# A change to a kernel

A Trainium2 kernel in Tile for eight cores. Each change is traced through the code before it is run; then its result is given, and at the end why.

## The inputs

From the reference program:

~~~python
D_MODEL = 1024
BATCH = 1
SEQ = 512
DEPTH = 2
HEAD_DIM = 64
N_HEADS = D_MODEL // HEAD_DIM
D_MIX = N_HEADS * HEAD_DIM
GLA_HEADS = N_HEADS // 4
NSA_HEADS = N_HEADS // 2
NSA_KV_HEADS = NSA_HEADS // 4
RET_HEADS = N_HEADS - GLA_HEADS - NSA_HEADS
GLA_W = GLA_HEADS * HEAD_DIM
NSA_W = NSA_HEADS * HEAD_DIM
NSA_KV_W = NSA_KV_HEADS * HEAD_DIM
RET_W = RET_HEADS * HEAD_DIM
GLA_LOWRANK = 16
GLA_TAU = 16.0
CHUNK = 64
CMP_LEN = 32
CMP_STRIDE = 16
CMP_HIDDEN = 128
SLC_LEN = 64
SLC_TOPK = 16
WINDOW = 512
Q_BLOCK = 128
ROPE_THETA = 10000.0
D_FF = 2816
FFN_HALF = 0.5
NORM_EPS = 1e-6
NEG_INF = -1e30
FORCED_SCORE = 1e4
N_ADA = 9
IN_SIZES = (GLA_W, GLA_W, GLA_W, GLA_W, GLA_LOWRANK,
            NSA_W, NSA_KV_W, NSA_KV_W, NSA_KV_W, NSA_KV_W, NSA_KV_W, NSA_KV_W, 3 * NSA_HEADS,
            RET_W, RET_W, RET_W, RET_W)
IN_W = sum(IN_SIZES)
IN_SPLITS = tuple(int(s) for s in np.cumsum(IN_SIZES)[:-1])
kernel_name = 'hybrid_gla_nsa_retnet_macaron_adaln'
def setup_float32(seed: int = 0) -> dict:
    key = jax.random.key(0)
    ks = jax.random.split(key, 23)
    f32 = jnp.float32
    def nrm(k, shape, scale):
        return jax.random.normal(k, shape, f32) * scale
    L, D = DEPTH, D_MODEL
    cmp_in = CMP_LEN * HEAD_DIM
    return {
        'x': nrm(ks[0], (BATCH, SEQ, D), 1.0),
        'c': nrm(ks[1], (BATCH, D), 1.0),
        'w_ada': nrm(ks[2], (L, D, N_ADA * D), 0.5 * D ** -0.5),
        'b_ada': nrm(ks[3], (L, N_ADA * D), 0.02),
        'norm_g': 1.0 + nrm(ks[4], (L, 3, D), 0.05),
        'ffn1_in': nrm(ks[5], (L, D, 2 * D_FF), D ** -0.5),
        'ffn1_out': nrm(ks[6], (L, D_FF, D), D_FF ** -0.5),
        'w_in': nrm(ks[7], (L, D, IN_W), D ** -0.5),
        'gla_a2': nrm(ks[8], (L, GLA_LOWRANK, GLA_W), GLA_LOWRANK ** -0.5),
        'gla_a_bias': nrm(ks[9], (L, GLA_W), 0.1),
        'gla_norm_g': 1.0 + nrm(ks[10], (L, HEAD_DIM), 0.05),
        'nsa_pe_k': nrm(ks[11], (L, CMP_LEN, HEAD_DIM), 0.1),
        'nsa_pe_v': nrm(ks[12], (L, CMP_LEN, HEAD_DIM), 0.1),
        'nsa_w1_k': nrm(ks[13], (L, cmp_in, CMP_HIDDEN), cmp_in ** -0.5),
        'nsa_w2_k': nrm(ks[14], (L, CMP_HIDDEN, HEAD_DIM), CMP_HIDDEN ** -0.5),
        'nsa_w1_v': nrm(ks[15], (L, cmp_in, CMP_HIDDEN), cmp_in ** -0.5),
        'nsa_w2_v': nrm(ks[16], (L, CMP_HIDDEN, HEAD_DIM), CMP_HIDDEN ** -0.5),
        'nsa_gate_bias': nrm(ks[17], (L, 3 * NSA_HEADS), 0.1),
        'ret_norm_g': 1.0 + nrm(ks[18], (L, HEAD_DIM), 0.05),
        'w_out': nrm(ks[19], (L, D_MIX, D), D_MIX ** -0.5),
        'ffn2_in': nrm(ks[20], (L, D, 2 * D_FF), D ** -0.5),
        'ffn2_out': nrm(ks[21], (L, D_FF, D), D_FF ** -0.5),
        'final_norm_g': 1.0 + nrm(ks[22], (D,), 0.05),
    }
def setup_float32(seed=0):
    import zlib
    import numpy as np
    out = dict(_drawn_inputs(seed))
    spreads = {}
    factors = {'gla_a_bias': 8.0,
     'gla_norm_g': 7.096,
     'nsa_pe_k': 8.0,
     'nsa_pe_v': 6.659,
     'nsa_w1_k': 3.261,
     'nsa_w2_k': 3.159,
     'nsa_gate_bias': 8.0,
     'ret_norm_g': 7.678}
    for name, (base, spread) in spreads.items():
        noise = np.random.default_rng([zlib.crc32(name.encode()), seed]).standard_normal(out[name].shape)
        drawn = base * np.exp(spread * noise) if base else spread * noise
        out[name] = jnp.asarray(drawn.astype(out[name].dtype))
    for name, factor in factors.items():
        out[name] = (out[name] * factor).astype(out[name].dtype)
    return out
def setup_inputs():
    return {k: jnp.asarray(v).astype(jnp.bfloat16) for k, v in setup_float32(0).items()}
~~~

## The kernel

This version passes the check below.

~~~python
import math
import numpy as np
import ml_dtypes
import concourse.tile as tile
from concourse import bass, mybir
BF = mybir.dt.bfloat16
F32 = mybir.dt.float32
ACT = mybir.ActivationFunctionType
ALU = mybir.AluOpType
AX = mybir.AxisListType.X
G8 = [list(range(8))]
PSUM = bass.MemoryType.PSUM
L, D, T = 2, 1024, 512
DFF = 2816
FS = DFF // 8
NP = 2
TP = T // NP
TO = TP // 8
NQ = TP // 128
NCH = TP // 64
NEG = -1e30
PACE = 400.0
DEPTH_Q = 3
EPS = 1e-6
AXES = ("core_a", "core_b", "hbm")
def input_shard_spec():
    return {
        "w_ada": (None, AXES, None),
        "c": (None, AXES),
        "ffn1_out": (None, AXES, None),
        "ffn2_out": (None, AXES, None),
    }
def _consts():
    bf = ml_dtypes.bfloat16
    c = {}
    c["ident"] = np.eye(128, dtype=np.float32).astype(bf)
    pm = np.zeros((128, 128), np.float32)
    for b in (0, 64):
        for i in range(64):
            pm[b + (i + 32) % 64, b + i] = 1.0
    c["perm"] = pm.astype(bf)
    half = 32
    inv = (10000.0 ** (-np.arange(half, dtype=np.float32) / half)).astype(np.float32)
    ang = np.arange(T, dtype=np.float32)[None, :] * inv[:, None]
    cos, sin = np.cos(ang), np.sin(ang)
    c64 = np.concatenate([cos, cos], 0)
    s64 = np.concatenate([-sin, sin], 0)
    one, zero = np.ones_like(c64), np.zeros_like(s64)
    c["cos"] = np.stack([np.concatenate([c64, one]), np.concatenate([c64, c64])]).astype(bf)
    c["sin"] = np.stack([np.concatenate([s64, zero]), np.concatenate([s64, s64])]).astype(bf)
    q = np.arange(128)
    causal = np.where(q[None, :] <= q[:, None], 0.0, NEG).astype(np.float32)
    c["causal"] = causal.astype(bf)
    t = np.arange(T)
    n = np.arange(32)
    valid = (16 * n[None, :] + 31 <= t[:, None]) & (n[None, :] < 31)
    v = valid.reshape(4, 128, 32).transpose(1, 0, 2)
    c["validc"] = v.astype(np.float32).astype(bf)
    c["maskc"] = np.where(v, 0.0, NEG).astype(np.float32).astype(bf)
    m2 = (q[:, None] <= q[None, :]) & (q[:, None] // 64 == q[None, :] // 64)
    c["mask2"] = m2.astype(np.float32).astype(bf)
    seg = np.ones((128, TP), np.float32)
    seg[:, ::64] = 0.0
    c["seg"] = seg
    vec = np.zeros((8, 128, 5), np.float32)
    for r in range(8):
        gla = r < 4
        vec[r, :, 0] = 1.0 / 16 if gla else 0.0
        vec[r, :, 1] = 0.0 if gla else 1.0 / 64
        vec[r, :, 2] = 0.0 if gla else np.log1p(-(2.0 ** (-5.0 - (r - 4))))
        vec[r, :, 3] = 1.0 if gla else 0.0
        vec[r, :, 4] = 0.0 if gla else 1.0
    c["vec"] = vec
    return c
def kernel(tc, ins, outs):
    nc = tc.nc
    V, S, GP, PE, SP = nc.vector, nc.scalar, nc.gpsimd, nc.tensor, nc.sync
    out = outs[0].rearrange("b t d -> (b t) d")
    x_in = ins["x"].rearrange("b t d -> (b t) d")
    LO, HI = slice(0, 64), slice(64, 128)
    from contextlib import ExitStack
    cn = {k: nc.inline_tensor(v, name="cst_" + k) for k, v in _consts().items()}
    with ExitStack() as es:
        E = es.enter_context
        cp = E(tc.sbuf_pool(name="const", bufs=1))
        wp = E(tc.sbuf_pool(name="wts", bufs=2))
        ap = E(tc.sbuf_pool(name="acts", bufs=2))
        pp = E(tc.sbuf_pool(name="pers", bufs=1))
        fm = E(tc.tile_pool(name="fm", bufs=2, space=PSUM))
        mm = E(tc.tile_pool(name="mm", bufs=2, space=PSUM))
        tpp = E(tc.tile_pool(name="tp", bufs=2, space=PSUM))
        acp = E(tc.tile_pool(name="ac", bufs=2, space=PSUM))
        last = [None]
        DEP = mybir.DependencyInfo(mybir.DependencyClass.Sync, mybir.DependencyReason.DATA)
        pe_ns = [0.0]
        def mmul(out_, **k):
            last[0] = PE.matmul(out_, **k)
            n = 1
            for d_ in out_.shape[1:]:
                n *= d_
            pe_ns[0] += max(25.0, n * 0.52)
            if pe_ns[0] > PACE and pacing[0]:
                pe_ns[0] = 0.0
                held = last[0]
                pump()
                last[0] = held
            return last[0]
        K = tc.keep_in_program_order
        loads = []
        pacing = [False]
        issued = []
        later = []
        def pump(n=1):
            for _ in range(n):
                run_later()
                if not loads:
                    return
                f = loads.pop(0)
                i = f()
                if len(issued) >= DEPTH_Q:
                    tc.add_manual_dep(i.ins, issued[-DEPTH_Q].ins.name, DEP, reason="bounded loads in flight")
                if not f.small:
                    issued.append(i)
                if f.after is not None:
                    later.append([3, f.tag, f.after])
        def run_later(tag=None):
            if not pacing[0]:
                return
            for e in later:
                e[0] -= 1
            while later and (later[0][0] <= 0 or any(e[1] == tag for e in later)):
                later.pop(0)[2]()
        def flush(tag):
            while any(f.tag == tag for f in loads):
                pump()
        def queue(tag, out_fn, src, after=None, small=False):
            def f():
                return SP.dma_start(out=out_fn(), in_=src)
            f.tag = tag
            f.after = after
            f.small = small
            loads.append(f)
        def psfm(shape):
            return fm.tile(shape, F32, name="psfm", tag="fm")
        def psmm(shape, dt=F32):
            return mm.tile(shape, dt, name="psmm", tag="mm")
        def pstp(shape, dt=BF):
            return tpp.tile(shape, dt, name="pstp", tag="tp")
        def psac(shape, dt=F32):
            return acp.tile(shape, dt, name="psac", tag="ac")
        def ctile(name, shape, dt, src, eng=None):
            t = cp.tile(shape, dt, name=name)
            (eng or SP).dma_start(out=t[:], in_=src)
            return t
        S.preload_act_table_set("natural_log_exp_and_others")
        ada0 = wp.tile([128, 2048], BF, name="ada0", tag="ada0", bufs=1)
        SP.dma_start(out=ada0[:], in_=ins["w_ada"][0, :, 0:2048])
        ccol = ctile("ccol", [128, 1], BF, ins["c"][0].unsqueeze(1), S)
        vs1 = cp.tile([128, 128], BF, name="vs1")
        vs2 = cp.tile([72, 128], BF, name="vs2")
        ba = ins["b_ada"].rearrange("l (r q) -> l r q", q=128)
        ident = ctile("ident", [128, 128], BF, cn["ident"][:, :], S)
        S.dma_start(out=vs1[0:72, :], in_=ba[0])
        S.dma_start(out=vs1[72:120, :], in_=ins["norm_g"].rearrange("l s (k q) -> (l s k) q", q=128))
        S.dma_start(out=vs1[120:128, :], in_=ins["final_norm_g"].rearrange("(k q) -> k q", q=128))
        S.dma_start(out=vs2[:, :], in_=ba[1])
        pid = SP.partition_id()
        grp = SP.snap(pid // 4)
        hh = SP.snap(pid % 4)
        gp_hh = GP.snap(GP.partition_id() % 4)
        dv_grp = V.snap(V.partition_id() // 4)
        xraw = []
        for p in range(NP):
            xr_ = ap.tile([TO, 1024], BF, name="xraw", tag="fs")
            SP.dma_start(out=xr_[:], in_=x_in[bass.ds(pid * TO + p * TP, TO), :])
            xraw.append(xr_)
        ADA = [(0, 0, 16), (0, 16, 72), (1, 0, 72)]
        wada = {}
        def load_ada(i):
            l, a, b = ADA[i]
            for s0 in range(a, b, 9):
                s1 = min(b, s0 + 9)
                def alloc(i=i, s0=s0, s1=s1):
                    t = wp.tile([128, 9 * 128], BF, name="wada", tag="wada", bufs=4)
                    wada[(i, s0)] = t
                    return t[:, 0:(s1 - s0) * 128]
                queue(("ada", i), alloc, ins["w_ada"][l, :, s0 * 128:s1 * 128], lambda i=i, s0=s0: ada_piece(i, s0))
        wada[(0, 0)] = ada0
        wada[(0, 9)] = ada0[:, 9 * 128:]
        win, wout = {}, {}
        def load_ffn(l, w):
            nm = ("ffn1", "ffn2")[w]
            src = ins[nm + "_in"][l].rearrange("(k p) n -> p k n", p=128)
            def win_alloc(h, k):
                if (l, w) not in win:
                    win[(l, w)] = wp.tile([128, 8, 2 * FS], BF, name="win", tag="win")
                return win[(l, w)][:, k:k + 2, h * FS:(h + 1) * FS]
            def wout_alloc(i, n):
                if (l, w) not in wout:
                    wout[(l, w)] = wp.tile([128, 3, 1024], BF, name="wout", tag="wout")
                return wout[(l, w)][0:n, i, :]
            tag = ("ffn", l, w)
            for h in range(2):
                for k in (0, 2, 4, 6):
                    queue(tag, lambda h=h, k=k: win_alloc(h, k), src[:, k:k + 2, bass.ds(pid * FS + h * DFF, FS)])
            for i, n in enumerate((128, 128, 96)):
                queue(tag, lambda i=i, n=n: wout_alloc(i, n), ins[nm + "_out"][l, i * 128:i * 128 + n, :])
        load_ffn(0, 0)
        pump(99)
        load_ada(1)
        pump(4)
        mw = {}
        def load_mix(l):
            src = ins["w_in"][l].rearrange("(k p) n -> p k n", p=128)
            lin = grp * 2344 + hh * 64
            tiles = {}
            mw[l] = tiles
            spec = {"wf": ([128, 8, 464], 2), "wv": ([128, 8, 259], 2), "w1": ([128, 8, 128], 2), "w2": ([128, 2, 64], 2),
                    "wo": ([128, 8, 1024], 1), "pe": ([8, 128], 2), "a2": ([16, 64], 2), "sv": ([128, 1], 2),
                    "gb": ([128, 3], 2), "ngr": ([128, 2, 64], 2)}
            def t(nm):
                if nm not in tiles:
                    tiles[nm] = wp.tile(spec[nm][0], BF, name=nm, tag=nm, bufs=spec[nm][1])
                return tiles[nm]
            def q(nm, view, s_):
                queue(("mix", l), lambda: view(t(nm)), s_, small=nm not in ("wf", "wv", "w1", "wo"))
            fc = [(1040 + pid * 64), lin, 1808 + grp * 64, lin + 256, 1552 + grp * 64, 1680 + grp * 64, 2064 + grp * 64]
            q("wf", lambda x: x[:, :, 448:464], src[:, :, 1024:1040])
            for i, c0 in enumerate(fc):
                q("wf", lambda x, i=i: x[:, :, i * 64:(i + 1) * 64], src[:, :, bass.ds(c0, 64)])
            for i, c0 in enumerate([1936 + grp * 64, 2192 + grp * 64, lin + 512, lin + 768]):
                q("wv", lambda x, i=i: x[:, :, i * 64:(i + 1) * 64], src[:, :, bass.ds(c0, 64)])
            q("wv", lambda x: x[:, :, 256:259], src[:, :, bass.ds(2320 + pid * 3, 3)])
            q("pe", lambda x: x[:, 0:64], ins["nsa_pe_k"][l, bass.ds(hh * 8, 8), :])
            q("pe", lambda x: x[:, 64:128], ins["nsa_pe_v"][l, bass.ds(hh * 8, 8), :])
            q("a2", lambda x: x[:], ins["gla_a2"][l][:, bass.ds(hh * 64, 64)])
            q("sv", lambda x: x[HI, 0:1], ins["gla_a_bias"][l, bass.ds(hh * 64, 64)].unsqueeze(1))
            q("ngr", lambda x: x[:, 0, :], ins["gla_norm_g"][l].partition_broadcast(128))
            q("ngr", lambda x: x[:, 1, :], ins["ret_norm_g"][l].partition_broadcast(128))
            q("gb", lambda x: x[:], ins["nsa_gate_bias"][l, bass.ds(pid * 3, 3)].partition_broadcast(128))
            q("w2", lambda x: x[:, 0, :], ins["nsa_w2_k"][l])
            q("w2", lambda x: x[:, 1, :], ins["nsa_w2_v"][l])
            for nm, r in (("nsa_w1_k", LO), ("nsa_w1_v", HI)):
                q("w1", lambda x, r=r: x[r], ins[nm][l, bass.ds(hh * 512, 512), :].rearrange("(l d) n -> d l n", d=64))
            w_out = ins["w_out"][l]
            for h in range(4):
                q("wo", lambda x, h=h: x[LO, 2 * h:2 * h + 2], w_out[256 + 128 * h:384 + 128 * h].rearrange("(r d) n -> d r n", d=64))
            for h in range(4):
                r0 = 128 * h if h < 2 else 768 + 128 * (h - 2)
                q("wo", lambda x, h=h: x[HI, 2 * h:2 * h + 2], w_out[r0:r0 + 128].rearrange("(r d) n -> d r n", d=64))
        def sigmoid(dst, src):
            S.activation(dst, src, ACT.Exp, scale=-1.0)
            S.activation(dst, dst, ACT.Ln, bias=1.0)
            S.activation(dst, dst, ACT.Exp, scale=-1.0)
        ones = cp.tile([128, 128], BF, name="ones")
        early = cp.tile([128, 8], F32, name="early")
        early2 = cp.tile([128, 8], F32, name="early2")
        V.memset(early[:], 0.0)
        GP.memset(early2[:], 0.0)
        V.tensor_copy(early[:, 0:1], early[:, bass.ds(dv_grp * 4, 1)])
        GP.tensor_copy(early2[:, 0:1], early2[:, bass.ds(gp_hh, 1)])
        epsc = cp.tile([128, 1], F32, name="epsc")
        V.memset(epsc[:], EPS)
        V.memset(ones[:], 1.0 / 1024)
        csil = cp.tile([128, 2], F32, name="csil")
        sigmoid(csil[:, 0:1], ccol[:])
        cs = cp.tile([128, 1], BF, name="cs")
        V.tensor_tensor(cs[:], csil[:, 0:1], ccol[:], op=ALU.mult)
        vsT = cp.tile([128, 200], F32, name="vsT")
        pt = pstp([128, 200])
        PE.transpose(pt[:, 0:128], vs1[:], ident[:])
        PE.transpose(pt[:, 128:200], vs2[:], ident[0:72, 0:72])
        V.tensor_copy(vsT[:], pt[:])
        bcol = {0: 0, 1: 128}
        gnorm = lambda l, s: vsT[:, 72 + l * 24 + s * 8: 72 + l * 24 + s * 8 + 8]
        fing = vsT[:, 120:128]
        mod = [cp.tile([128, 72], F32, name=f"mod{l}") for l in range(L)]
        Am = [cp.tile([128, 3, 8], F32, name=f"Am{l}") for l in range(L)]
        Gm = [cp.tile([128, 3, 8], F32, name=f"Gm{l}") for l in range(L)]
        snds = {}
        def ada_piece(i, s0):
            l, a, b = ADA[i]
            if i not in snds:
                snds[i] = cp.tile([128, b - a], F32, name=f"adas{i}")
            s1 = min(b, s0 + 9)
            ps = psac([128, 9])
            t = wada[(i, s0)]
            for j in range(s0, s1):
                mi = PE.matmul(ps[:, j - s0:j - s0 + 1], lhsT=t[:, (j - s0) * 128:(j - s0 + 1) * 128], rhs=cs[:], start=True, stop=True)
                if i and j == s0:
                    K(mi)
            cpi = V.tensor_copy(snds[i][:, s0 - a:s1 - a], ps[:, 0:s1 - s0])
            if i:
                K(cpi)
        def emit_ada(i):
            l, a, b = ADA[i]
            n = b - a
            if i == 0:
                for s0 in range(a, b, 9):
                    ada_piece(i, s0)
            flush(("ada", i))
            run_later(("ada", i))
            snd = snds[i]
            rcv = ap.tile([128, 8, 72], F32, name="adar", tag="adar", bufs=1)[:, :, 0:n]
            with tc.collective(replica_groups=G8, shared_outs=[rcv], sems=1, stream="ada") as cc:
                inc = cc.remote_dma_broadcast_einops(rcv, snd[:], remote_sem=cc.sems[0], repeat="R p f -> S p R f")
                cc.wait_inc(cc.sems[0], inc, acquire=[rcv])
            m = mod[l]
            V.tensor_reduce(m[:, a:b], rcv.rearrange("p r j -> p j r"), axis=AX, op=ALU.add)
            V.tensor_tensor(m[:, a:b], m[:, a:b], vsT[:, bcol[l] + a:bcol[l] + b], op=ALU.add)
            for s in range(3):
                if a <= (3 * s + 1) * 8 < b:
                    V.scalar_tensor_tensor(Am[l][:, s, :], m[:, (3 * s + 1) * 8:(3 * s + 2) * 8], 1.0, gnorm(l, s),
                                           op0=ALU.add, op1=ALU.mult)
                if a <= (3 * s + 2) * 8 < b:
                    V.tensor_scalar(Gm[l][:, s, :], m[:, (3 * s + 2) * 8:(3 * s + 3) * 8], 1.0 if s == 1 else 0.5,
                                    None, op0=ALU.mult)
        shift = lambda l, s: mod[l][:, 3 * s * 8:3 * s * 8 + 8]
        xres = []
        for p in range(NP):
            xt = cp.tile([128, 8, TO], F32, name=f"xres{p}")
            pt = pstp([128, 8, TO])
            for k in range(8):
                PE.transpose(pt[:, k, :], xraw[p][:, k * 128:(k + 1) * 128], ident[0:TO, 0:TO])
            V.tensor_copy(xt[:], pt[:])
            xres.append(xt)
        emit_ada(0)
        bc = lambda a: a.unsqueeze(2).to_broadcast([128, 8, TO])
        bk = lambda a: a.unsqueeze(1).to_broadcast([128, 8, TO])
        def rsqrt(v, shape, nm, scale=1.0):
            y = ap.tile(shape, F32, name=nm, tag=nm)
            S.activation(y[:], v, ACT.Ln, bias=epsc[:], scale=scale)
            S.activation(y[:], y[:], ACT.Exp, scale=-0.5)
            return y
        def rstd_of(p):
            sq = ap.tile([128, 8, TO], BF, name="sq", tag="sq")
            S.activation(sq[:], xres[p][:], ACT.Square)
            ps = psac([128, TO])
            for k in range(8):
                mmul(ps[:], lhsT=ones[:], rhs=sq[:, k, :], start=k == 0, stop=k == 7)
            return rsqrt(ps[:], [128, TO], "rs_")
        def norm(l, s, p):
            xa = ap.tile([128, 8, TO], F32, name="xa", tag="xa")
            GP.tensor_tensor(xa[:], xres[p][:], bc(Am[l][:, s, :]), op=ALU.mult)
            r = rstd_of(p)
            V.tensor_tensor(xa[:], xa[:], bk(r[:]), op=ALU.mult)
            hs = ap.tile([128, 8, TO], BF, name="hs", tag="hs")
            V.tensor_tensor(hs[:], xa[:], bc(shift(l, s)), op=ALU.add)
            hg = ap.tile([128, 8, TP], BF, name=f"hg{p}", tag=f"hg{p}", bufs=1)
            with tc.collective(replica_groups=G8, shared_outs=[hg[:]], sems=1, stream=f"p{p}") as cc:
                inc = cc.remote_dma_broadcast_einops(hg[:], hs[:], remote_sem=cc.sems[0], repeat="R p k t -> S p k (R t)")
                cc.wait_inc(cc.sems[0], inc, acquire=[hg[:]])
            return hg
        v3 = lambda a: a.rearrange("p (r t) -> p r t", t=TO)
        def ffn(l, w, p, hg, mid=None):
            s = 2 * w
            wi, wo = win[(l, w)], wout[(l, w)]
            act = ap.tile([128, 3, TP], BF, name="act", tag=f"act{p}")
            for i, n in enumerate((128, 128, 96)):
                ps = psfm([128, 2, TP])
                for h in range(2):
                    for k in range(8):
                        c0 = h * FS + i * 128
                        mmul(ps[0:n, h, :], lhsT=wi[:, k, c0:c0 + n], rhs=hg[:, k, :], start=k == 0, stop=k == 7)
                th = ap.tile([128, TP], F32, name="th", tag="th")
                sigmoid(th[0:n], ps[0:n, 0, :])
                V.tensor_tensor(th[0:n], th[0:n], ps[0:n, 0, :], op=ALU.mult)
                V.tensor_tensor(act[0:n, i, :], th[0:n], ps[0:n, 1, :], op=ALU.mult)
            if mid is not None:
                mid()
            yss = [ap.tile([128, 8, 4, TO], BF, name="ys", tag=f"ys{h}") for h in range(2)]
            yrs = [ap.tile([128, 8, 4, TO], BF, name="yr", tag=f"yr{h}") for h in range(2)]
            fl = lambda a: a.rearrange("p r j t -> p r (j t)")
            with tc.collective(replica_groups=G8, shared_outs=[y[:] for y in yrs], sems=2, stream=f"p{p}") as cc:
                incs = []
                for h in range(2):
                    for j2 in range(2):
                        ps = psfm([128, 2, TP])
                        for j in range(2):
                            mt = h * 4 + j2 * 2 + j
                            for i, n in enumerate((128, 128, 96)):
                                mmul(ps[:, j, :], lhsT=wo[0:n, i, mt * 128:(mt + 1) * 128], rhs=act[0:n, i, :], start=i == 0, stop=i == 2)
                        S.copy(yss[h][:, :, j2 * 2:j2 * 2 + 2, :], ps[:].rearrange("p j (r t) -> p r j t", t=TO))
                    incs.append(cc.remote_dma_broadcast_einops(fl(yrs[h][:]), fl(yss[h][:]), remote_sem=cc.sems[h], rearrange="R p S f -> S p R f"))
                for h in range(2):
                    cc.wait_inc(cc.sems[h], incs[h], acquire=[yrs[h][:]])
            for h in range(2):
                pa = psac([128, 4, TO])
                for r in range(8):
                    mmul(pa[:], lhsT=ident[:], rhs=yrs[h][:, r, :, :], start=r == 0, stop=r == 7)
                update(l, s, p, pa, h * 4, 4)
        def update(l, s, p, ps, m0, n):
            u = ap.tile([128, 8, TO], F32, name="upd", tag="upd")
            V.tensor_tensor(u[:, 0:n, :], ps[:], Gm[l][:, s, m0:m0 + n].unsqueeze(2).to_broadcast([128, n, TO]), op=ALU.mult)
            V.tensor_tensor(xres[p][:, m0:m0 + n, :], xres[p][:, m0:m0 + n, :], u[:, 0:n, :], op=ALU.add)
        mc = {}
        def load_consts():
            def q(k, shape, dt, src):
                mc[k] = cp.tile(shape, dt, name=k)
                queue(("mix", 0), lambda: mc[k][:], src, small=True)
            for k in ("perm", "causal", "mask2"):
                q(k, [128, 128], BF, cn[k][:, :])
            for k in ("maskc", "validc"):
                q(k, [128, 4, 32], BF, cn[k][:, :, :])
            q("cos", [128, T], BF, cn["cos"][bass.ds(grp, 1), :, :].rearrange("o p t -> (o p) t"))
            q("sin", [128, T], BF, cn["sin"][bass.ds(grp, 1), :, :].rearrange("o p t -> (o p) t"))
            q("seg", [128, TP], F32, cn["seg"][:, :])
            q("vec", [128, 5], F32, cn["vec"][bass.ds(pid, 1), :, :].rearrange("o p t -> (o p) t"))
        mst = {}
        def mix_setup(l):
            wf, wv, w1, w2, wo, pe, a2, sv, gb, ngr = (mw[l][k] for k in ("wf", "wv", "w1", "w2", "wo", "pe", "a2", "sv", "gb", "ngr"))
            d = {}
            pt = pstp([128, 8])
            K(PE.transpose(pt[:], pe[:], ident[0:8, 0:8]))
            d["peT"] = pp.tile([128, 8], BF, name="peT")
            V.tensor_copy(d["peT"][:], pt[:])
            ng = pp.tile([128, 64], F32, name="ng")
            K(V.tensor_scalar(ng[:], ngr[:, 0, :], mc["vec"][:, 3:4], None, op0=ALU.mult))
            V.scalar_tensor_tensor(ng[:], ngr[:, 1, :], mc["vec"][:, 4:5], ng[:], op0=ALU.mult, op1=ALU.add)
            d["ng"] = ng
            ab = pp.tile([128, 1], F32, name="ab")
            K(V.tensor_copy(ab[HI], sv[HI, 0:1]))
            d["ab"] = ab
            d["ksl"] = pp.tile([128, T], BF, name="ksl")
            d["kw"] = pp.tile([64, T], BF, name="kw")
            d["kvc"] = pp.tile([128, T + 32], BF, name="kvc")
            d["kvg"] = pp.tile([128, 8, 32], BF, name="kvg")
            d["vall"] = pp.tile([128, 4, 192], BF, name="vall")
            d["sh"] = pp.tile([128, 2, 32], BF, name="sh")
            d["kcT"] = pp.tile([64, 32], BF, name="kcT")
            d["St"] = pp.tile([128, 9, 64], F32, name="St")
            V.memset(d["St"][HI, 0, :], 0.0)
            mst[l] = d
        def mix(l, p, hg):
            wf, wv, w1, w2, wo, pe, a2, sv, gb, ngr = (mw[l][k] for k in ("wf", "wv", "w1", "w2", "wo", "pe", "a2", "sv", "gb", "ngr"))
            d = mst[l]
            sl = slice(p * TP, (p + 1) * TP)
            ksl, kw, kvc, kvg, vall, sh, kcT, St = (d[k] for k in ("ksl", "kw", "kvc", "kvg", "vall", "sh", "kcT", "St"))
            def proj(c0, n):
                ps = psmm([128, TP])
                for k in range(8):
                    mmul(ps[0:n, :], lhsT=wf[:, k, c0:c0 + n], rhs=hg[:, k, :], start=k == 0, stop=k == 7)
                return ps
            def rot(raw, dst, rows):
                pr = psmm([128, TP])
                mmul(pr[rows], lhsT=mc["perm"][rows, rows], rhs=raw[rows, :], start=True, stop=True)
                t1 = ap.tile([128, TP], BF, name="t1", tag="t1")
                GP.tensor_tensor(t1[rows], raw[rows], mc["cos"][rows, sl], op=ALU.mult)
                t2 = ap.tile([128, TP], BF, name="t2", tag="t2")
                V.tensor_tensor(t2[rows], pr[rows], mc["sin"][rows, sl], op=ALU.mult)
                V.tensor_tensor(dst, t1[rows], t2[rows], op=ALU.add)
            ALLR = slice(0, 128)
            n0 = 0 if p == 0 else (p * TP) // 16 - 1
            n1 = ((p + 1) * TP) // 16 - 1
            NN, NC = n1 - n0, n1
            lr_ps = proj(448, 16)
            lrs = ap.tile([16, TP], BF, name="lrs", tag="lrs")
            S.copy(lrs[:], lr_ps[0:16])
            p3 = proj(256, 128)
            V.tensor_copy(kvc[:, sl], p3[:])
            zp = psmm([128, TP])
            mmul(zp[HI, :], lhsT=a2[:], rhs=lrs[:], start=True, stop=True)
            ft = lambda nm: ap.tile([128, TP], F32, name=nm, tag=nm)
            c64 = lambda a: a.rearrange("p (c i) -> p c i", i=64)
            mn, ab = ft("mn"), ft("abz")
            V.tensor_scalar(mn[HI], zp[HI], d["ab"][HI], 0.0, op0=ALU.add, op1=ALU.min)
            S.activation(ab[HI], zp[HI], ACT.Abs, bias=d["ab"][HI])
            S.activation(ab[HI], ab[HI], ACT.Exp, scale=-1.0)
            S.activation(ab[HI], ab[HI], ACT.Ln, bias=1.0)
            V.tensor_tensor(mn[HI], mn[HI], ab[HI], op=ALU.subtract)
            V.tensor_scalar(mn[HI], mn[HI], mc["vec"][HI, 0:1], mc["vec"][HI, 2:3], op0=ALU.mult, op1=ALU.add)
            bb = ft("bb")
            V.tensor_tensor_scan(bb[HI], mc["seg"][HI], mn[HI], 0.0, op0=ALU.mult, op1=ALU.add)
            kvw = kvc[:, bass.ds(gp_hh * 8 + 16 * n0, 16 * NN)].rearrange("p (n j) -> p j n", j=16)[:, 0:8, :]
            GP.tensor_tensor(kvg[:, :, n0:n1], kvw, d["peT"][:].unsqueeze(2).to_broadcast([128, 8, NN]), op=ALU.add)
            csd = ap.tile([128, 2 * NN], F32, name="csd", tag="csd")
            for a, rows in ((0, LO), (1, HI)):
                ph = psac([128, NN])
                for i in range(8):
                    mmul(ph[:], lhsT=w1[rows, i, :], rhs=kvg[rows, i, n0:n1], start=i == 0, stop=i == 7)
                V.tensor_copy(csd[:, a * NN:(a + 1) * NN], ph[:])
            crv = ap.tile([128, 8, 2 * NN], F32, name="crv", tag="crv")
            with tc.collective(replica_groups=G8, shared_outs=[crv[:]], sems=1, stream="c") as cc:
                inc = cc.remote_dma_broadcast_einops(crv[:], csd[:], remote_sem=cc.sems[0], repeat="R p f -> S p R f")
                cc.wait_inc(cc.sems[0], inc, acquire=[crv[:]])
            p0 = proj(0, 128)
            raw0 = ap.tile([128, TP], BF, name="raw0", tag="raw0")
            S.activation(raw0[:], p0[:], ACT.Copy, scale=0.125)
            p1 = proj(128, 128)
            raw1 = ap.tile([128, TP], BF, name="raw1", tag="raw1")
            V.tensor_copy(raw1[:], p1[:])
            p2 = proj(384, 64)
            raw2 = ap.tile([64, TP], BF, name="raw2", tag="raw2")
            S.copy(raw2[:], p2[0:64])
            gl = ap.tile([128, NQ, 67], F32, name="gl", tag="gl")
            sg = ap.tile([128, NQ, 67], F32, name="sg", tag="sg")
            for b in range(NQ):
                pv = psmm([128, 259])
                for k in range(8):
                    mmul(pv[:], lhsT=hg[:, k, b * 128:(b + 1) * 128], rhs=wv[:, k, :], start=k == 0, stop=k == 7)
                S.copy(vall[:, p * NQ + b, :], pv[:, 0:192])
                S.copy(gl[:, b, 0:64], pv[:, 192:256])
                V.tensor_tensor(gl[:, b, 64:67], pv[:, 256:259], gb[:], op=ALU.add)
            sigmoid(sg[:], gl[:])
            GP.tensor_tensor(sg[:, :, 0:64], sg[:, :, 0:64], d["ng"][:].unsqueeze(1).to_broadcast([128, NQ, 64]), op=ALU.mult)
            GP.tensor_tensor(sg[:, :, 0:64], sg[:, :, 0:64], gl[:, :, 0:64], op=ALU.mult)
            rot0 = ap.tile([128, TP], BF, name="rot0", tag="rot0")
            rot(raw0, rot0[:], ALLR)
            rot(raw1, ksl[:, sl], ALLR)
            rot(raw2, kw[:, sl], LO)
            Eb = ap.tile([128, TP], BF, name="Eb", tag="Eb")
            Ei = ap.tile([128, TP], BF, name="Ei", tag="Ei")
            El = ap.tile([128, NCH], F32, name="El", tag="El")
            S.activation(Eb[HI], bb[HI], ACT.Exp)
            S.activation(Ei[HI], bb[HI], ACT.Exp, scale=-1.0)
            S.activation(El[HI].unsqueeze(2), c64(bb[HI, :])[:, :, 63:64], ACT.Exp)
            bt = lambda nm: ap.tile([128, TP], BF, name=nm, tag=nm)
            qd, kd, kd2 = bt("qd"), bt("kd"), bt("kd2")
            V.tensor_tensor(qd[HI], rot0[HI], Eb[HI], op=ALU.mult)
            V.tensor_tensor(kd[HI], ksl[HI, sl], Ei[HI], op=ALU.mult)
            GP.tensor_tensor(c64(kd2[HI, :]), c64(kd[HI, :]), El[HI].unsqueeze(2).to_broadcast([64, NCH, 64]), op=ALU.mult)
            pk = pstp([128, NQ, 64])
            for b in range(NQ):
                PE.transpose(pk[:, b, :], kd2[HI, b * 128:(b + 1) * 128], ident[HI, HI])
            k2T = ap.tile([128, NQ, 64], BF, name="k2T", tag="k2T")
            S.copy(k2T[:], pk[:])
            pat = psmm([128, TP])
            for b in range(NQ):
                bs = slice(b * 128, (b + 1) * 128)
                mmul(pat[:, bs], lhsT=kd[HI, bs], rhs=qd[HI, bs], start=True, stop=True)
            at = bt("at")
            V.tensor_tensor(at[:].rearrange("p (b i) -> p b i", i=128), pat[:].rearrange("p (b i) -> p b i", i=128),
                            mc["mask2"][:].unsqueeze(1).to_broadcast([128, NQ, 128]), op=ALU.mult)
            pkv = [psac([128, NQ, 64]) for _ in range(2)]
            for c in range(NCH):
                rows = slice((c % 2) * 64, (c % 2) * 64 + 64)
                mmul(pkv[c % 2][HI, c // 2, :], lhsT=k2T[rows, c // 2, :], rhs=vall[rows, p * NQ + c // 2, 128:192],
                          start=True, stop=True)
            c0 = p * NCH
            for c in range(NCH):
                V.scalar_tensor_tensor(St[HI, c0 + c + 1, :], St[HI, c0 + c, :], El[HI, c:c + 1],
                                       pkv[c % 2][HI, c // 2, :], op0=ALU.mult, op1=ALU.add)
            Sb = ap.tile([128, NCH, 64], BF, name="Sb", tag="Sb")
            S.copy(Sb[HI], St[HI, c0:c0 + NCH, :])
            po = psmm([128, NQ, 64])
            for b in range(NQ):
                bs = slice(b * 128, (b + 1) * 128)
                mmul(po[:, b, :], lhsT=at[:, bs], rhs=vall[:, p * NQ + b, 128:192], start=True, stop=False)
                for c in (2 * b, 2 * b + 1):
                    rw = slice((c % 2) * 64, (c % 2) * 64 + 64)
                    mmul(po[rw, b, :], lhsT=qd[HI, c * 64:(c + 1) * 64], rhs=Sb[HI, c, :], start=False, stop=True)
            mean = ap.tile([128, NQ], F32, name="mean", tag="mean")
            V.tensor_reduce(mean[:], po[:], axis=AX, op=ALU.add)
            V.tensor_scalar(mean[:], mean[:], mc["vec"][:, 1:2], None, op0=ALU.mult)
            oc = ap.tile([128, NQ, 64], F32, name="oc", tag="oc")
            b3 = lambda a: a.unsqueeze(2).to_broadcast([128, NQ, 64])
            V.tensor_tensor(oc[:], po[:], b3(mean[:]), op=ALU.subtract)
            sqo = ap.tile([128, NQ, 64], F32, name="sqo", tag="sqo")
            S.activation(sqo[:], oc[:], ACT.Square)
            var = ap.tile([128, NQ], F32, name="varo", tag="varo")
            V.tensor_reduce(var[:], sqo[:], axis=AX, op=ALU.add)
            rso = rsqrt(var[:], [128, NQ], "ro_", scale=1.0 / 64)
            V.tensor_tensor(oc[:], oc[:], b3(rso[:]), op=ALU.mult)
            ocat = ap.tile([128, NQ, 128], BF, name="ocat", tag="ocat")
            V.tensor_tensor(ocat[:, :, 64:128], oc[:], sg[:, :, 0:64], op=ALU.mult)
            omix = ap.tile([128, TP], BF, name="omix", tag="omix")
            hsum = ap.tile([128, 2 * NN], F32, name="hsum", tag="hsum")
            V.tensor_reduce(hsum[:], crv[:, bass.ds(dv_grp * 4, 4), :].rearrange("p r f -> p f r"), axis=AX, op=ALU.add)
            th = ap.tile([128, 2 * NN], F32, name="thc", tag="thc")
            sigmoid(th[:], hsum[:])
            V.tensor_tensor(sh[:, :, n0:n1], th[:].rearrange("p (a n) -> p a n", a=2), hsum[:].rearrange("p (a n) -> p a n", a=2), op=ALU.mult)
            pk_ = psac([64, NN])
            mmul(pk_[:], lhsT=w2[:, 0, :], rhs=sh[:, 0, n0:n1], start=True, stop=True)
            S.copy(kcT[:, n0:n1], pk_[:])
            pv_ = psac([32, 64])
            mmul(pv_[0:NC], lhsT=sh[:, 1, 0:NC], rhs=w2[:, 1, :], start=True, stop=True)
            vcs = ap.tile([32, 64], BF, name="vcs", tag="vcs")
            S.copy(vcs[0:NC], pv_[0:NC])
            psc = psac([128, NQ, 32])
            for b in range(NQ):
                bs = slice(b * 128, (b + 1) * 128)
                mmul(psc[:, b, 0:NC], lhsT=raw0[LO, bs], rhs=kcT[:, 0:NC], start=True, stop=False)
                mmul(psc[:, b, 0:NC], lhsT=ident[:], rhs=mc["maskc"][:, p * NQ + b, 0:NC], start=False, stop=True)
            sums = ap.tile([128, NQ, 3], F32, name="sums", tag="sums")
            mxc = ap.tile([128, NQ], F32, name="mxc", tag="mxc")
            V.tensor_reduce(mxc[:], psc[:, :, 0:NC], axis=AX, op=ALU.max)
            dc = ap.tile([128, NQ, 32], F32, name="dc", tag="dc")
            V.tensor_tensor(dc[:, :, 0:NC], psc[:, :, 0:NC], mxc[:].unsqueeze(2).to_broadcast([128, NQ, NC]), op=ALU.subtract)
            S.activation(dc[:, :, 0:NC], dc[:, :, 0:NC], ACT.Exp)
            ec = ap.tile([128, NQ, 32], BF, name="ec", tag="ec")
            V.tensor_tensor(ec[:, :, 0:NC], dc[:, :, 0:NC], mc["validc"][:, p * NQ:(p + 1) * NQ, 0:NC], op=ALU.mult)
            V.tensor_reduce(mxc[:], ec[:, :, 0:NC], axis=AX, op=ALU.add)
            V.tensor_scalar(sums[:, :, 0], mxc[:], 1e-30, None, op0=ALU.max)
            pct = pstp([32, NQ, 128])
            for b in range(NQ):
                PE.transpose(pct[0:NC, b, :], ec[:, b, 0:NC], ident[:])
            ecT = ap.tile([32, NQ, 128], BF, name="ecT", tag="ecT")
            S.copy(ecT[0:NC], pct[0:NC])
            for b in range(NQ):
                gq = p * NQ + b
                bs = slice(b * 128, (b + 1) * 128)
                nk = gq + 1
                pT = ap.tile([128, 2, 512], BF, name="pT", tag="pT")
                for a, kk in ((0, ksl), (1, kw)):
                    ps = psmm([128, 512])
                    if gq:
                        mmul(ps[:, 0:gq * 128], lhsT=rot0[LO, bs], rhs=kk[LO, 0:gq * 128], start=True, stop=True)
                    mmul(ps[:, gq * 128:nk * 128], lhsT=rot0[LO, bs], rhs=kk[LO, gq * 128:nk * 128], start=True, stop=False)
                    mmul(ps[:, gq * 128:nk * 128], lhsT=ident[:], rhs=mc["causal"][:], start=False, stop=True)
                    nm = ap.tile([128, 1], F32, name="nm", tag="nm", bufs=4)
                    V.tensor_reduce(nm[:], ps[:, 0:nk * 128], axis=AX, op=ALU.max, negate=True)
                    pr = ap.tile([128, 512], BF, name="pr", tag="pr")
                    S.activation(pr[:, 0:nk * 128], ps[:, 0:nk * 128], ACT.Exp, bias=nm[:], accum_out=sums[:, b, 1 + a:2 + a])
                    ptp = pstp([128, 512])
                    for k in range(nk):
                        ks_ = slice(k * 128, (k + 1) * 128)
                        PE.transpose(ptp[:, ks_], pr[:, ks_], ident[:])
                    V.tensor_copy(pT[:, a, 0:nk * 128], ptp[:, 0:nk * 128])
                po3 = psac([128, 3, 64])
                mmul(po3[:, 0, :], lhsT=ecT[0:NC, b, :], rhs=vcs[0:NC], start=True, stop=True)
                for a in range(2):
                    for k in range(nk):
                        mmul(po3[:, 1 + a, :], lhsT=pT[:, a, k * 128:(k + 1) * 128], rhs=vall[:, k, a * 64:(a + 1) * 64],
                                  start=k == 0, stop=k == nk - 1)
                cf = ap.tile([128, 3], F32, name="cf", tag="cf")
                V.reciprocal(cf[:], sums[:, b, :])
                V.tensor_tensor(cf[:], sg[:, b, 64:67], cf[:], op=ALU.mult)
                o3 = ap.tile([128, 3, 64], F32, name="o3", tag="o3")
                V.tensor_tensor(o3[:], po3[:], cf[:].unsqueeze(2).to_broadcast([128, 3, 64]), op=ALU.mult)
                with nc.allow_low_precision("sum of three gated branches"):
                    V.tensor_reduce(ocat[:, b, 0:64], o3[:].rearrange("p c d -> p d c"), axis=AX, op=ALU.add)
                ptn = pstp([128, 128])
                PE.transpose(ptn[:], ocat[:, b, :], ident[:])
                S.copy(omix[:, bs], ptn[:])
            orx = ap.tile([128, 8, TO], BF, name="orx", tag="orx")
            with tc.collective(replica_groups=G8, shared_outs=[orx[:]], sems=1, stream=f"p{p}") as cc:
                inc = cc.remote_dma_broadcast_einops(orx[:], v3(omix[:]), remote_sem=cc.sems[0], rearrange="R p S f -> S p R f")
                cc.wait_inc(cc.sems[0], inc, acquire=[orx[:]])
            py = psac([128, 8, TO])
            for mt in range(8):
                for r in range(8):
                    mmul(py[:, mt, :], lhsT=wo[:, r, mt * 128:(mt + 1) * 128], rhs=orx[:, r, :], start=r == 0, stop=r == 7)
            update(l, 1, p, py, 0, 8)
        def final(p):
            xf = ap.tile([128, 8, TO], F32, name="xf", tag="xa")
            GP.tensor_tensor(xf[:], xres[p][:], bc(fing), op=ALU.mult)
            r = rstd_of(p)
            xb = ap.tile([128, 8, TO], BF, name="xb", tag="hs")
            V.tensor_tensor(xb[:], xf[:], bk(r[:]), op=ALU.mult)
            pt = pstp([TO, 1024])
            for k in range(8):
                PE.transpose(pt[:, k * 128:(k + 1) * 128], xb[:, k, :], ident[:])
            fs = ap.tile([TO, 1024], BF, name="fs", tag="fs")
            V.tensor_copy(fs[:], pt[:])
            fg = wp.tile([TO, 8, 1024], BF, name="fg", tag="wo", bufs=1)
            with tc.collective(replica_groups=G8, shared_outs=[fg[:]], sems=1, stream=f"p{p}") as cc:
                inc = cc.remote_dma_broadcast_einops(fg[:], fs[:], remote_sem=cc.sems[0], repeat="R p f -> S p R f")
                cc.wait_inc(cc.sems[0], inc, acquire=[fg[:]])
            SP.dma_start(out=out[p * TP:(p + 1) * TP, :].rearrange("(r t) d -> t r d", t=TO), in_=fg[:])
        hg = [None] * NP
        load_consts()
        load_mix(0)
        load_ffn(0, 1)
        A, B = 0, 1
        hg[A] = norm(0, 0, A)
        hg[B] = norm(0, 0, B)
        pacing[0] = True
        ffn(0, 0, A, hg[A], mid=lambda: emit_ada(1))
        flush(("mix", 0))
        for l in range(L):
            mix_setup(l)
            hg[A] = norm(l, 1, A)
            mix(l, A, hg[A])
            ffn(l, 0, B, hg[B])
            flush(("ffn", l, 1))
            if l == 0:
                load_ffn(1, 0)
            hg[A] = norm(l, 2, A)
            hg[B] = norm(l, 1, B)
            if l == 0:
                load_ada(2)
            mix(l, B, hg[B])
            if l == 0:
                load_mix(1)
            ffn(l, 1, A, hg[A])
            if l == 0:
                emit_ada(2)
            if l + 1 < L:
                flush(("ffn", l + 1, 0))
                hg[A] = norm(l + 1, 0, A)
            else:
                final(A)
            hg[B] = norm(l, 2, B)
            if l + 1 < L:
                ffn(l + 1, 0, A, hg[A])
                flush(("mix", l + 1))
            ffn(l, 1, B, hg[B])
            if l + 1 < L:
                load_ffn(l + 1, 1)
                hg[B] = norm(l + 1, 0, B)
        final(B)
~~~

## The check

Each version is built for the chip and then run in the instruction-level simulator with its race detector on. The run must end, and the outputs must be finite and agree with the reference within bounds. A version can fail by a data race, a semaphore race, a deadlock, NaN or inf, wrong values, a read of memory that it has not written, or a refusal by the build. The simulator fills memory that was never written with NaN and refuses most reads of bytes that still belong to an earlier tile. Tile gives a tile its slot at its first write; tiles of one tag take their slots in the order in which the code first writes them, while other ready work may be reordered; a deadlock over slots is found when the kernel is built.

## Change 1, to the kernel above

~~~diff
--- before.py
+++ after.py
@@ -90,6 +90,7 @@
         mm = E(tc.tile_pool(name="mm", bufs=2, space=PSUM))
         tpp = E(tc.tile_pool(name="tp", bufs=2, space=PSUM))
         acp = E(tc.tile_pool(name="ac", bufs=2, space=PSUM))
+        exp_ = E(tc.tile_pool(name="ex", bufs=2, space=PSUM))
         last = [None]
         DEP = mybir.DependencyInfo(mybir.DependencyClass.Sync, mybir.DependencyReason.DATA)
         pe_ns = [0.0]
@@ -146,6 +147,15 @@
             return mm.tile(shape, dt, name="psmm", tag="mm")
         def pstp(shape, dt=BF):
             return tpp.tile(shape, dt, name="pstp", tag="tp")
+        def psex(shape, dt=F32):
+            return exp_.tile(shape, dt, name="psex", tag="ex")
+        marks = {}
+        ORDER = mybir.DependencyInfo(mybir.DependencyClass.NoSync, mybir.DependencyReason.DATA)
+        def mark(key):
+            marks[key] = last[0]
+        def order(first, key):
+            if key in marks:
+                tc.add_manual_dep(first.ins, marks[key].ins.name, ORDER, reason="issue order")
         def psac(shape, dt=F32):
             return acp.tile(shape, dt, name="psac", tag="ac")
         def ctile(name, shape, dt, src, eng=None):
@@ -335,7 +345,7 @@
         def rstd_of(p):
             sq = ap.tile([128, 8, TO], BF, name="sq", tag="sq")
             S.activation(sq[:], xres[p][:], ACT.Square)
-            ps = psac([128, TO])
+            ps = psex([128, TO])
             for k in range(8):
                 mmul(ps[:], lhsT=ones[:], rhs=sq[:, k, :], start=k == 0, stop=k == 7)
             return rsqrt(ps[:], [128, TO], "rs_")
@@ -343,6 +353,7 @@
             xa = ap.tile([128, 8, TO], F32, name="xa", tag="xa")
             GP.tensor_tensor(xa[:], xres[p][:], bc(Am[l][:, s, :]), op=ALU.mult)
             r = rstd_of(p)
+            mark(("var", l, s, p))
             V.tensor_tensor(xa[:], xa[:], bk(r[:]), op=ALU.mult)
             hs = ap.tile([128, 8, TO], BF, name="hs", tag="hs")
             V.tensor_tensor(hs[:], xa[:], bc(shift(l, s)), op=ALU.add)
@@ -352,7 +363,7 @@
                 cc.wait_inc(cc.sems[0], inc, acquire=[hg[:]])
             return hg
         v3 = lambda a: a.rearrange("p (r t) -> p r t", t=TO)
-        def ffn(l, w, p, hg, mid=None):
+        def ffn(l, w, p, hg, mid=None, behind={}):
             s = 2 * w
             wi, wo = win[(l, w)], wout[(l, w)]
             act = ap.tile([128, 3, TP], BF, name="act", tag=f"act{p}")
@@ -361,7 +372,9 @@
                 for h in range(2):
                     for k in range(8):
                         c0 = h * FS + i * 128
-                        mmul(ps[0:n, h, :], lhsT=wi[:, k, c0:c0 + n], rhs=hg[:, k, :], start=k == 0, stop=k == 7)
+                        mi = mmul(ps[0:n, h, :], lhsT=wi[:, k, c0:c0 + n], rhs=hg[:, k, :], start=k == 0, stop=k == 7)
+                        if h == 0 and k == 0:
+                            order(mi, behind.get(f"g{i}"))
                 th = ap.tile([128, TP], F32, name="th", tag="th")
                 sigmoid(th[0:n], ps[0:n, 0, :])
                 V.tensor_tensor(th[0:n], th[0:n], ps[0:n, 0, :], op=ALU.mult)
@@ -379,16 +392,19 @@
                         for j in range(2):
                             mt = h * 4 + j2 * 2 + j
                             for i, n in enumerate((128, 128, 96)):
-                                mmul(ps[:, j, :], lhsT=wo[0:n, i, mt * 128:(mt + 1) * 128], rhs=act[0:n, i, :], start=i == 0, stop=i == 2)
+                                mi = mmul(ps[:, j, :], lhsT=wo[0:n, i, mt * 128:(mt + 1) * 128], rhs=act[0:n, i, :], start=i == 0, stop=i == 2)
+                                if i == j == j2 == 0:
+                                    order(mi, behind.get(f"o{h}"))
                         S.copy(yss[h][:, :, j2 * 2:j2 * 2 + 2, :], ps[:].rearrange("p j (r t) -> p r j t", t=TO))
                     incs.append(cc.remote_dma_broadcast_einops(fl(yrs[h][:]), fl(yss[h][:]), remote_sem=cc.sems[h], rearrange="R p S f -> S p R f"))
                 for h in range(2):
                     cc.wait_inc(cc.sems[h], incs[h], acquire=[yrs[h][:]])
             for h in range(2):
-                pa = psac([128, 4, TO])
+                pa = psex([128, 4, TO])
                 for r in range(8):
                     mmul(pa[:], lhsT=ident[:], rhs=yrs[h][:, r, :, :], start=r == 0, stop=r == 7)
                 update(l, s, p, pa, h * 4, 4)
+            mark(("sum", l, s, p))
         def update(l, s, p, ps, m0, n):
             u = ap.tile([128, 8, TO], F32, name="upd", tag="upd")
             V.tensor_tensor(u[:, 0:n, :], ps[:], Gm[l][:, s, m0:m0 + n].unsqueeze(2).to_broadcast([128, n, TO]), op=ALU.mult)
@@ -671,7 +687,7 @@
             mix_setup(l)
             hg[A] = norm(l, 1, A)
             mix(l, A, hg[A])
-            ffn(l, 0, B, hg[B])
+            ffn(l, 0, B, hg[B], behind={"g2": ("sum", 0, 0, A), "o0": ("var", 0, 1, A)} if l == 0 else {})
             flush(("ffn", l, 1))
             if l == 0:
                 load_ffn(1, 0)
@@ -694,7 +710,7 @@
             if l + 1 < L:
                 ffn(l + 1, 0, A, hg[A])
                 flush(("mix", l + 1))
-            ffn(l, 1, B, hg[B])
+            ffn(l, 1, B, hg[B], behind={"o0": ("sum", l + 1, 0, A), "o1": ("var", l + 1, 1, A)})
             if l + 1 < L:
                 load_ffn(l + 1, 1)
                 hg[B] = norm(l + 1, 0, B)
~~~

### Trace

1. The hunks, in order.
 - Pools: adds `exp_ = E(tc.tile_pool(name="ex", bufs=2, space=PSUM))`, a fifth PSUM pool in the same `ExitStack`.
 - Helpers: adds `psex` (tag "ex", default F32), a dictionary `marks`, a NoSync dependency `ORDER`, and `mark` and `order`.
 - `rstd_of`: the variance accumulator moves from tag "ac" to tag "ex", shape `[128, TO]`.
 - `norm`: records `("var", l, s, p)` after `rstd_of`.
 - `ffn` signature: gains `behind={}`.
 - `ffn` first projection: keeps the matmul in `mi` and may add an edge under `g{i}`.
 - `ffn` second projection: the same under `o{h}`.
 - `ffn` tail: `pa` moves from "ac" to "ex", shape `[128, 4, TO]`; records `("sum", l, s, p)`.
 - Main loop: two `ffn` calls for half B receive `behind` keys.

2. Constants first. `T = 512`, `NP = 2`, so `TP = 256`, `TO = 32`, `NQ = 2`, `NCH = 4`. A PSUM partition has 16 KiB in 8 banks of 2 KiB, as the Trainium skill's PSUM page gives.

3. PSUM space, pool by pool. Each pool has one tag, and tiles of one tag share `bufs` slots sized to the largest tile.
 - "fm": `psfm([128, 2, TP])` in F32 is 2·256·4 = 2048 bytes, one bank; two slots, 2 banks.
 - "mm": the largest is `psmm([128, 512])` in F32, 2048 bytes; two slots, 2 banks.
 - "tp": the largest is `pstp([TO, 1024])` in BF, 1024·2 = 2048 bytes; two slots, 2 banks.
 - "ac": the largest is `py = psac([128, 8, TO])` in F32, 8·32·4 = 1024 bytes. A PSUM slot is padded to one bank, so 2048; two slots, 2 banks.
 - Sum before the change: 8 banks, 16384 bytes per partition. It is exactly full, which agrees with the earlier version building.

4. The new pool. "ex" holds `[128, TO]` F32, 32·4 = 128 bytes, and `[128, 4, TO]` F32, 4·32·4 = 512 bytes. Padded to a bank, a slot is 2048 bytes; two slots are 2 banks. The new sum is 10 banks, 20480 bytes, against 8 banks and 16384 bytes.

5. Does some pool shrink or close to make room? No hunk edits the lines `fm`, `mm`, `tpp` or `acp`; each still has `bufs=2`. All five are entered through `E = es.enter_context`, so all stay open until the end of the `with ExitStack() as es` block, which covers the whole kernel. No lifetime ends early enough to lend its banks to "ex".

6. Could the small tiles of "ac" and "ex" be packed into shared banks? Unpadded the bytes would be 4096 + 4096 + 4096 + 2048 + 1024 = 15360, which is below 16384. The padding is therefore what decides. The slot rule pads every PSUM tile to one bank, and two live tiles never share a bank; the Trainium skill's PSUM page gives the hardware reason, since two engines in one bank and quadrant at once raise a collision. Under that rule packing is not available, and 10 banks do not fit in 8. The pool cannot be placed, which is a failure while building.

7. Does moving users out of "ac" reduce what "ac" reserves? Its remaining users include `py`, `psc`, `po3`, `ph`, `pkv` and `ada_piece`'s `psac([128, 9])`. `pkv` takes two at once. The pool still reserves its two slots whatever the number of users.

8. The operands of the moved accumulators. `ps = psex([128, TO])` is written by PE with `start=k == 0` through `stop=k == 7` and read by ScalarE's `Ln` in `rsqrt`. `pa` is written by eight matmuls with `rhs=yrs[h][:, r, :, :]` and read by VectorE in `update`. F32 in PSUM, TensorE writing and ScalarE or VectorE reading are all allowed. Each accumulation begins with its own `start`, so stale bits do not matter. Nothing fails here.

9. Names and closures. `mark` reads `last[0]`, which is set by every `mmul`. `pump` can emit `ada_piece` matmuls, but those use `PE.matmul` directly and `mmul` restores `last[0] = held`, so the mark is the final matmul of the variance or sum. `last` is defined before the helpers. `behind={}` is only read with `.get`, so the shared default is harmless. A missing key yields `order(mi, None)`, and `None in marks` is false, so no edge is added.

10. Are the edges able to close a cycle? The question is whether a marked matmul depends on the one held behind it.
 - l = 0, `ffn(0, 0, B)`: "g2" names `("sum", 0, 0, A)`, recorded by `ffn(0, 0, A)` before the loop. "o0" names `("var", 0, 1, A)`, recorded by `norm(0, 1, A)` just after `mix_setup(0)`. Both are earlier in code.
 - l = 0, `ffn(0, 1, B)`: "o0" names `("sum", 1, 0, A)`, recorded by `ffn(1, 0, A)` a few lines above. "o1" names `("var", 1, 1, A)`, which is recorded only in the next trip by `norm(1, 1, A)`; the key is absent, so no edge.
 - l = 1, `ffn(1, 1, B)`: keys with l = 2 never exist, so no edge.
 Every edge goes from a later instruction to an earlier one in code, and both are on PE, so NoSync relies only on queue order. The Trainium skill's TensorE page states that matmuls start and complete in program order. No cycle follows from data edges that also point backward.

11. Slots with these edges. In `ffn(0, 0, B)` the held "g2" tile is the third "fm" tile of the call, and what it waits for uses "ex", written earlier in code. The earlier `pa` tiles are released by `update`, which needs only `Gm` and `xres`. No slot wait on "fm" by the marked matmuls appears. This closes as no deadlock.

12. The reduction in `ffn` allocates two `pa` tiles, `h = 0, 1`, one after the other, and `rstd_of` allocates one; two "ex" slots rotate among them in code order. Values are unchanged from the version with "ac", since every tile is fully written before being read.

13. Weighing. The ordering hunks check out: keys, marks and operands are sound, and the new edges point backward. The space count does not: 2 + 2 + 2 + 2 banks were already all eight, and the "ex" pool asks for two more while every other pool remains open. That is met during building, on every schedule, before any simulated instruction. The remaining doubt is only whether small slots might be packed below a bank, which the bank-padding rule denies. The forecast is a refusal by the build for lack of PSUM space.

Verdict before the run: the build refuses it (chance of passing: 3 in 100).

### Result

The version was refused by the build.

~~~text
ValueError: Not enough space for pool "ex" with 4 kb per partition, max_allocated=0 in MemoryType.PSUM. There was 0 banks left
Pool allocated at kernel.py:105
~~~

## Trying a fix

Steps 3 and 4 found it: "fm", "mm", "tp" and "ac" hold all eight banks ("0 banks left"), and "ex" asks two more, the message's 4 kb. Two slots must go: one from "ex", one from "tp", whose tiles never overlap in code; `pkv` needs both of "ac".

~~~diff
--- before.py
+++ after.py
@@ -89,7 +89,7 @@
         fm = E(tc.tile_pool(name="fm", bufs=2, space=PSUM))
         mm = E(tc.tile_pool(name="mm", bufs=2, space=PSUM))
-        tpp = E(tc.tile_pool(name="tp", bufs=2, space=PSUM))
+        tpp = E(tc.tile_pool(name="tp", bufs=1, space=PSUM))
         acp = E(tc.tile_pool(name="ac", bufs=2, space=PSUM))
-        exp_ = E(tc.tile_pool(name="ex", bufs=2, space=PSUM))
+        exp_ = E(tc.tile_pool(name="ex", bufs=1, space=PSUM))
         last = [None]
         DEP = mybir.DependencyInfo(mybir.DependencyClass.Sync, mybir.DependencyReason.DATA)
~~~

The pools now take 2 + 2 + 1 + 2 + 1 = 8 banks. The new risk is a slot deadlock: every `pstp` and `psex` tile is read out before the next of its tag is written in code, and the added edges point backward, so each slot wait looks to earlier code. Of PSUM tiles, `pump` emits only `psac` ones. A fault hidden behind the build refusal, in the edges or in altered scheduling, is the remaining doubt. Chance of passing: 86 in 100.

The patched version passed the check.

The run confirms that eight banks build, and that this program passes with one "tp" slot and one "ex" slot; it was not run on a chip. The patch cures the shortage and keeps the separate pool and the ordering edges. It gives up the overlap of two "tp" tiles and of two accumulators in "ex". Neither of the two changed lines was tested alone; by the count, either one alone leaves nine banks.

## Why change 1 failed

The deciding rule is Tile's: a PSUM slot takes at least a whole 2 KiB bank, however small its tile, and every open pool reserves its slots. Before the change the accumulators of `rstd_of` and the tail of `ffn` shared the slots of "ac", and the four pools filled PSUM exactly. The patched version keeps the ordering edges and passes, so they did not cause the refusal.

On a chip. The build refuses this version, so no program exists and nothing reaches a chip.

The trace in hindsight. Steps 3 to 6 decided it. The message settles the doubt of step 6 about packing small slots, since it charges two whole banks for "ex" slots whose largest tile is 512 bytes.

Step 11 says too much with "needs only `Gm` and `xres`": `update` also reads `pa` itself and writes a tile of tag "upd", which is released by the addition that follows, so its conclusion stands.

Steps 10 and 11 are supported by the patched version, which keeps the same edges and the separate "ex" pool, there with one slot. Step 12 counts two rotating "ex" slots; the run shows that one is enough. The edges with two "ex" slots were not run.

To carry over. When a change opens another PSUM pool, count whole 2 KiB banks per slot times `bufs` for each tag of every PSUM pool open at that moment, not the bytes of the tiles, and compare the sum with 8.
